# A change to a kernel

A Trainium2 kernel in raw Bass. Each change is traced through the code before it is run; then its result is given, and at the end why.

## The inputs

From the reference program:

~~~python
D_MODEL = 1024
BATCH = 1
SEQ = 1024
DEPTH = 1
GRID_W = 64
CTX_LEN = 256
N_BRANCH = 4
CONF_D = 512
CONF_K = 31
SSD_D = 768
SSD_HEADS = 12
SSD_HEAD_DIM = 64
SSD_GROUPS = 4
SSD_HPG = SSD_HEADS // SSD_GROUPS
SSD_STATE = 128
SSD_CONV_K = 3
SSD_CHUNK = 128
SSD_BC = SSD_GROUPS * SSD_STATE
SSD_XBC = SSD_D + 2 * SSD_BC
SSD_PROJ = SSD_D + SSD_XBC + 2 * SSD_HEADS
HY_D = 512
HY_ORDER = 2
HY_SHORT_K = 3
HY_EMB = 33
HY_BANDS = (HY_EMB - 1) // 2
HY_HID = 64
HY_N_FILT = HY_ORDER * 2 * HY_D
HY_MIN_DECAY = math.log(1e-2) / 1.5
HY_MAX_DECAY = math.log(1e-2) / 0.3
SC_D = 512
SC_K = 3
OFF_A = 0
OFF_B = OFF_A + 2 * CONF_D
OFF_C = OFF_B + SSD_PROJ
OFF_D = OFF_C + 3 * HY_D
OFF_G = OFF_D + 3 * SC_D
PROJ_TOTAL = OFF_G + N_BRANCH * D_MODEL
MOE_GROUPS = 4
MOE_EPG = 8
MOE_EXPERTS = MOE_GROUPS * MOE_EPG
MOE_TOP_K = 2
MOE_FF = 512
MOE_BLOCK = 128
DN_ALPHA = (2 * DEPTH) ** 0.25
DN_BETA = (8 * DEPTH) ** -0.25
LN_EPS = 1e-5
F32 = jnp.float32
~~~

The reference program's inputs, by name, type and shape:

~~~text
x: float32 [1, 1024, 1024]
c: float32 [1, 1024]
ctx: float32 [1, 256, 1024]
c_ctx: float32 [1024]
w_mod: float32 [1, 1024, 6144]
b_mod: float32 [1, 6144]
ln_g: float32 [1, 2, 1024]
ln_b: float32 [1, 2, 1024]
w_in: float32 [1, 1024, 10776]
conf_dw_w: float32 [1, 31, 512]
conf_dw_b: float32 [1, 512]
conf_ln_g: float32 [1, 512]
conf_ln_b: float32 [1, 512]
ssd_conv_w: float32 [1, 3, 1792]
ssd_conv_b: float32 [1, 1792]
ssd_a_log: float32 [1, 2, 12]
ssd_dt_bias: float32 [1, 2, 12]
ssd_d: float32 [1, 12]
ssd_norm_g: float32 [1, 768]
hy_short_w: float32 [1, 3, 1536]
hy_short_b: float32 [1, 1536]
hy_w1: float32 [1, 33, 64]
hy_b1: float32 [1, 64]
hy_w2: float32 [1, 64, 64]
hy_b2: float32 [1, 64]
hy_freq: float32 [1, 2, 64]
hy_w3: float32 [1, 64, 2048]
hy_bias: float32 [1, 2, 512]
sc_conv_w: float32 [1, 3, 512]
w_branch_a: float32 [1, 512, 1024]
w_branch_b: float32 [1, 768, 1024]
w_branch_c: float32 [1, 512, 1024]
w_branch_d: float32 [1, 512, 1024]
w_out: float32 [1, 1024, 1024]
rt_group_w: float32 [1, 1024, 4]
rt_group_b: float32 [1, 4]
rt_expert_w: float32 [1, 1024, 32]
rt_expert_b: float32 [1, 32]
ex_w_gate: float32 [1, 32, 1024, 512]
ex_w_up: float32 [1, 32, 1024, 512]
ex_w_down: float32 [1, 32, 512, 1024]
~~~

## The kernel

This version passes the check below. Parts that the changes do not touch are left out, as marked.

~~~python
import math
from dataclasses import dataclass
from contextlib import ExitStack, contextmanager
import numpy as np
import concourse.bass as bass
from concourse import mybir
F32 = mybir.dt.float32
F32R = mybir.dt.float32r
I32 = mybir.dt.int32
ALU = mybir.AluOpType
ACT = mybir.ActivationFunctionType
AX = mybir.AxisListType
P = 128
D = 1024
T = 1024
KT = D // P
# ... lines 17 to 29 left out
HY_D = 512
# ... lines 31 to 48 left out
HALF_C = HY_D // CH_HALVES
# ... lines 50 to 63 left out
    at, first = 0, {}
# ... lines 65 to 70 left out
EARLY = 2 * KT
# ... lines 72 to 77 left out
OFF_D = OFF_C + 3 * HY_D
# ... lines 79 to 83 left out
COLS = {
    "b_mod": EARLY, "hy_b1": 1, "hy_b2": 1, "hy_f1": 1, "hy_f2": 1,
# ... lines 86 to 93 left out
CONSTS = {
    "ident": P, "upto": P, "from": P, "before": P, "iota": P,
# ... lines 96 to 98 left out
    at, out = 0, {}
# ... lines 100 to 103 left out
COL_AT, N_COLS = places(COLS)
ROW_AT, N_ROWS = places(ROWS)
CONST_AT, N_CONSTS = places(CONSTS)
def shape_constants():
# ... lines 108 to 111 left out
    put("ident", np.eye(P))
# ... lines 113 to 127 left out
    deltas = np.abs(np.linspace(math.log(1e-2) / 1.5, math.log(1e-2) / 0.3, 4 * HY_D, dtype=np.float32))
# ... lines 129 to 154 left out
    kt, n = w.shape[0] // P, w.shape[1] // P
# ... lines 156 to 162 left out
        self.eng, self.sem, self.start, self.steps = eng, sem, 0, 0
# ... lines 164 to 171 left out
        before, steps = self.start, self.steps
# ... lines 173 to 181 left out
class Ring:
    def __init__(self, nc, ctx):
        self.nc = nc
        self.buf = ctx.enter_context(nc.sbuf_tensor("ring", [P, RING, KT * P], F32))
        self.rest = twin(nc, "ring", [P, RING, KT * P])
        self.landed = [ctx.enter_context(nc.semaphore(f"ring_landed{s}")) for s in range(RING)]
        self.freed = ctx.enter_context(nc.semaphore("ring_freed"))
# ... lines 189 to 192 left out
        at = 0
# ... lines 194 to 200 left out
    def load(self, sp, item, slot, src):
        sp.wait_ge(self.freed, item + 1)
        sp.dma_start(self.buf[:, slot, 0:src.shape[-1]], src).then_inc(self.landed[slot], 16)
# ... lines 204 to 216 left out
                for slot in range(RING):
                    self.load(sp, j * RING + (base + RING + slot), slot, source(j + 1, slot))
        turn = count // RING
        if count % RING:
            for slot in range(RING):
                if slot < count % RING:
                    self.load(sp, base + turn * RING + slot, slot, source(turn, slot))
                else:
                    sp.wait_ge(self.freed, base + turn * RING + slot + 1)
                    sp.sem_inc(self.landed[slot], 16)
        if n + 1 < len(self.segments):
            base, count, source, _ = self.segments[n + 1]
            for slot in range(RING):
                self.load(sp, base + slot, slot, source(0, slot))
    def arrived(self, pe, base, turn, slot):
        pe.wait_ge(self.landed[slot], turn * 16 + (base // RING + 1) * 16)
    def done(self, item):
        return item + RING + 1
class Kernel:
    def __init__(self, nc, a, ctx):
        self.nc, self.a = nc, a
        self.ring = Ring(nc, ctx)
        sb = self.resident(ctx)
        self.uT = sb("uT", [P, KT, T])
        self.uT_rest = twin(nc, "uT", [P, KT, T])
        self.spare = sb("spare", [P, KT, T])
        self.uT_upper = twin(nc, "uT_upper", [P, KT, T])
        self.cols = sb("cols", [P, N_COLS])
        self.consts = sb("consts", [P, N_CONSTS])
        self.ones = sb("ones", [P, P])
        self.mod = sb("mod", [P, EARLY, 2])
        self.ccs = sb("ccs", [P, KT, 2])
        self.norm = sb("norm", [P, 2, 2 * HY_D // P])
        self.ps = ctx.enter_context(nc.psum_tensor("ps", [P, 8, 512], F32))
    def resident(self, ctx):
        return lambda name, shape, dt=F32: ctx.enter_context(self.nc.sbuf_tensor(f"sb_{name}", shape, dt))
    def col(self, name, i=0, n=1):
        at = COL_AT[name][0] + i
        return self.cols[:, at:at + n]
    def const(self, name, i=0, n=None):
        at, end = CONST_AT[name]
        return self.consts[:, at + i:end if n is None else at + i + n]
    def row(self, name):
        at, end = ROW_AT[name]
        return self.a["rows"][0, at:end].partition_broadcast(P)
    @contextmanager
    def stage(self, name):
        nc, sems = self.nc, []
        with ExitStack() as ctx:
            def sb(n, shape, dt=F32):
                return ctx.enter_context(nc.sbuf_tensor(f"{name}_{n}", shape, dt))
            def sem(n):
                s = nc.alloc_semaphore(f"{name}_{n}")
                sems.append(s)
                return s
            yield sb, sem
            nc.clear_and_free_semaphores(sems)
            nc.all_engine_barrier()
    def split_product(self, slot, upper, x_rest, x_upper, out, cols, kt=KT, ready=None):
        lo, hi = cols
        for k in range(kt):
            weights = slice(k * P, (k + 1) * P)
            if ready is not None:
                ready(k)
            w = upper[:, slot % upper.shape[1], weights]
            parts = ((w, x_upper), (w, x_rest), (self.ring.rest[:, slot, weights], x_upper))
            for n, (weight, x) in enumerate(parts):
                last = self.nc.tensor.matmul(out, weight, x[:, k, lo:hi], start=(k == 0 and n == 0),
                                             stop=(k == kt - 1 and n == 2))
        return last
    def split(self, v, ch, x, upper, rest, ready):
        ch.step(self.nc.vector.tensor_copy(upper, x))
        ch.wait()
        self.nc.vector.tensor_tensor(rest, x, upper.bitcast(F32), ALU.subtract).then_inc(ready, 1)
    def product(self, slot, rhs, out, cols, kt=KT):
        for k in range(kt):
            last = self.nc.tensor.matmul(out, self.ring.buf[:, slot, k * P:(k + 1) * P],
                                         rhs[:, k, cols[0]:cols[1]], start=(k == 0), stop=(k == kt - 1))
        return last
# ... lines 296 to 305 stand in the diff
    with k.stage("front") as (sb, sem):
        sb("arena", [P, 25 * kilo // 4])
        def at(name, kb, shape, dt=F32):
            return placed(nc, f"front_{name}", shape, dt, base_at + int(kb * kilo))
        even, odd = at("even", 0, [P, TT, 2, HY_D]), at("odd", 32, [P, TT, 2, HY_D])
        mag_sum = at("mag_sum", 64, [P, 2, 2, HY_D])
# ... lines 312 to 318 stand in the diff
        spec = at("spec", 72, [P, 2, RADIX, HY_D])
        upper = at("upper", 104, [P, 2, KT * P], F32R)
        window = k.uT[:, :, :].rearrange("p (b k) t -> p b (k t)", b=4)
        filt = k.spare[:, 4:6, :].rearrange("p b (d c) -> p b d c", d=2)
        mags = k.spare[:, 6:8, :].rearrange("p b (d c) -> p b d c", d=2)
        flat = scratch[:, :, :].rearrange("p k t -> p (k t)")
        spot = 2 * (T + 2)
        line = flat[:, 0:spot].rearrange("p (b t) -> p b t", b=2)
        conv = flat[:, spot:spot + 2 * T].rearrange("p (b t) -> p b t", b=2)
        shaped = flat[:, spot + 2 * T:spot + 4 * T].rearrange("p (b t) -> p b t", b=2)
        cc_in, feat_in, w3_in, consts_in, deltas_in, silu_c = (sem(x) for x in (
            "cc_in", "feat_in", "w3_in", "consts_in", "deltas_in", "silu_c"))
        pre_ready, arg_ready, hid_ready = sem("pre_ready"), sem("arg_ready"), sem("hid_ready")
        filt_mm, filt_read, window_ready = sem("filt_mm"), sem("filt_read"), sem("window_ready")
# ... lines 333 to 338 stand in the diff
            "sums_mm", "second_ready", "sums_read", "spec_ready"))
        stored, last_stored = [sem("stored0"), sem("stored1")], sem("last_stored")
        cast, w_split, blank, lined, hy_dve, convolved, shaped_ready, turned_mm, turned_ready = (sem(x) for x in (
            "cast", "w_split", "blank", "lined", "hy_dve", "convolved", "shaped_ready", "turned_mm", "turned_ready"))
        mod_base = ring.claim(EARLY)
        dft_base = ring.claim(len(units))
        hy_base = ring.claim(n_hy)
        def split_at(n):
            return {2: (0, 1), 3: (2,), 4: (3, 4), 5: (5,), 6: (6, 7)}.get(n, ())
        def store(eng, n, done):
            kt, comp, o = units[n]
            eng.wait_ge(spec_ready, 2 * n + 2)
            for h in range(CH_HALVES):
                eng.dma_start(a["spectra"][(o * CH_HALVES + h) * KTILES + kt, :, comp, :, :],
                              spec[:, n % 2, :, h * HALF_C:(h + 1) * HALF_C]).then_inc(done, 16)
        def stored_all(eng):
            for b in range(2):
                eng.wait_ge(stored[b], 2 * 16 * len(range(b, len(units) - 1, 2)))
            eng.wait_ge(last_stored, 2 * 16)
        def sums_done(eng, n):
            if n % HY_ORDER:
                eng.wait_ge(ring.freed, ring.done(dft_base + n))
            else:
                eng.wait_ge(sums_mm, n // HY_ORDER + 1)
        def banks(m):
            return 2 * (m % 2)
        with nc.Block() as block:
            @block.sync
            def _(sp):
                sp.dma_start(cc[:, :, :], a["ccT"]).then_inc(cc_in, 16)
                for dst, src in ((featT[:, :], a["featT"]), (w1[:, :], a["hy_w1"]), (k.cols[:, :], a["cols"]),
                                 (w2[:, :], a["hy_w2"])):
                    sp.dma_start(dst, src).then_inc(feat_in, 16)
                sp.dma_start(w3[:, :], a["hy_w3"]).then_inc(w3_in, 16)
                sp.dma_start(k.consts[:, :], a["consts"]).then_inc(consts_in, 16)
                sp.dma_start(deltas[:, :], a["neg_deltas"][0].partition_broadcast(P)).then_inc(deltas_in, 16)
                sp.dma_start(bias[:, :, :].rearrange("p o c -> p (o c)"),
                             a["rows"][:, ROW_AT["hy_bias"][0]:ROW_AT["hy_bias"][1]]).then_inc(bias_in, 16)
                ring.stream(sp)
                sp.wait_ge(filt_read, len(halves))
                sp.dma_start(k.uT[:, :, :], a["xT"].rearrange("(k p) t -> p k t", p=P)).then_inc(x_in, 16)
                ring.stream(sp)
                store(sp, len(units) - 1, last_stored)
                ring.stream(sp)
                stored_all(sp)
            @block.tensor
            def _(pe):
                def modulation(m):
                    slot = m % RING
                    ring.arrived(pe, mod_base, m // RING, slot)
# ... lines 389 to 396 stand in the diff
                        pe.wait_ge(filt_read, n - 1)
                    for d in range(2):
                        for q in (n, n + 1):
                            t, o = halves[q]
                            h, spot = t // 4, t % 4 * P
                            part = slice(h * HY_HID, (h + 1) * HY_HID)
                            row = 2 * o + d
                            mm = nc.tensor.matmul(ps[:, 2 * (q % 3) + d, :], hid[part, 1, spot:spot + P],
                                                  w3[part, row * HY_D:(row + 1) * HY_D], start=True, stop=True)
                            if d:
                                mm.then_inc(filt_mm, 1)
                def block_sum(n, bank, slot, first, of):
                    kt, comp, o = units[n]
                    for i, t in enumerate(of):
                        mm = nc.tensor.matmul(ps[:, 4 * (n % 2) + bank, :],
                                              ring.buf[:, slot, (first + i) * P:(first + i + 1) * P],
                                              (even, odd)[comp][:, t, o, :], start=(i == 0), stop=(i == len(of) - 1))
                    return mm
                def norms():
                    pe.wait_ge(summed, len(halves) + 1)
                    pe.wait_ge(ones_set, 1)
                    for o in range(HY_ORDER):
                        for d in range(2):
                            nc.tensor.matmul(ps[0:1, 4 + o, :], k.ones[:, 0:1], mag_sum[:, o, d, :],
                                             start=(d == 0), stop=(d == 1))
                        for m in range(HM):
                            for d in range(2):
                                mm = nc.tensor.matmul(ps[:, 7, o * HM + m:o * HM + m + 1],
                                                      mag_sum[:, o, d, m * P:(m + 1) * P], k.ones[:, 0:1],
                                                      start=(d == 0), stop=(d == 1))
                    mm.then_inc(norm_mm, 1)
                def project(m):
                    pe.wait_ge(w_split, m + 1)
                    if m == 0:
                        pe.wait_ge(u_split, KT)
                        pe.wait_ge(sums_read, len(units) - 1)
                    if m >= 2:
                        pe.wait_ge(lined, m - 1)
                    for h, cols in enumerate(HALVES):
                        mm = k.split_product(m % RING, upper, k.uT_rest, k.uT_upper, ps[:, banks(m) + h, :], cols)
                    mm.then_inc(ring.freed, 1)
                def turn(m):
                    pe.wait_ge(shaped_ready, m + 1)
                    if m < 2:
                        pe.wait_ge(sums_read, len(units))
                    else:
                        pe.wait_ge(turned_ready, m - 1)
                    for c in range(CHUNKS):
                        spot = RADIX * P * (c % PER_R)
                        tokens = slice(spot + c // PER_R, spot + RADIX * P, RADIX)
                        mm = nc.tensor.transpose(ps[:, 4 + banks(m) + c // 4, (c % 4) * P:(c % 4 + 1) * P],
                                                 shaped[:, m % 2, tokens], k.const("ident"))
                    mm.then_inc(turned_mm, 1)
                pe.wait_ge(feat_in, 64)
                for h, (lo, hi) in enumerate(HALVES):
# ... lines 452 to 466 stand in the diff
                m = AHEAD
                for j, more in enumerate(AFTER_PAIR):
                    filters(2 * j)
                    for _ in range(more):
# ... lines 471 to 480 stand in the diff
                    if n == 0:
                        pe.wait_ge(folded, 2 * len(halves))
                    elif n == 1:
                        pe.wait_ge(norm_read, 3)
                        pe.wait_ge(mod_done, 1)
                    else:
                        pe.wait_ge(sums_read, n - 1)
                    if n == 2:
                        pe.wait_ge(bias_added, 1)
                    ring.arrived(pe, dft_base, n // RING, slot)
                    block_sum(n, 1, slot, 2, (4, 5))
                    block_sum(n, 0, slot, 0, (0, 1))
                    mm = block_sum(n, 2, slot, 4, (2, 3, 6, 7))
                    if last:
                        mm.then_inc(ring.freed, 1)
                    if n == 0:
                        norms()
                    ring.arrived(pe, dft_base, n // RING, slot + 1)
                    block_sum(n, 3, slot + 1, 0, (2, 3, 6, 7)).then_inc(ring.freed if last else sums_mm, 1)
                for m in range(n_hy):
                    project(m)
                    if m:
                        turn(m - 1)
                turn(n_hy - 1)
            @block.scalar
# ... lines 506 to 518 stand in the diff
                    nc.scalar.activation(window[:, i % 4, :], deltas[:, :], ACT.Exp,
                                         scale=k.const("t01", tiles[i], 1)).then_inc(window_ready, 1)
                done_after = [AHEAD + sum(AFTER_PAIR[:j + 1]) for j in range(len(AFTER_PAIR))]
                act.wait_ge(consts_in, 16)
                act.wait_ge(deltas_in, 16)
                decay(0)
                decay(1)
                two = 0
                while 2 * two + 1 < AHEAD:
                    modulated_rows(two)
                    two += 1
                for n in range(len(halves)):
                    act.wait_ge(filt_ready, n + 1)
                    if n >= 2:
                        act.wait_ge(summed, n)
                    nc.scalar.activation(mags[:, n % 2, :, :], filt[:, n % 2, :, :], ACT.Abs).then_inc(mags_ready, 1)
                    if n % 2 == 0 and 2 + n // 2 < TT:
                        decay(2 + n // 2)
                    if n % 2:
                        while 2 * two + 1 < done_after[n // 2]:
                            modulated_rows(two)
                            two += 1
                for n in range(len(units)):
                    sums_done(act, n)
                    if n >= 2:
                        act.wait_ge(sums_read, n - 1)
                    nc.scalar.copy(second[:, n % 2, :], ps[:, 4 * (n % 2) + 1, :]).then_inc(second_ready, 1)
                    for kt in split_at(n):
                        act.wait_ge(x_in, 16)
                        act.wait_ge(mod_done, 1)
                        nc.scalar.activation(k.uT[:, kt, :], k.uT[:, kt, :], ACT.Identity, bias=k.mod[:, kt, 0:1],
                                             scale=k.mod[:, 8 + kt, 0:1]).then_inc(modulated, 1)
                        act.wait_ge(modulated, kt + 1)
                        nc.scalar.copy(k.uT_upper[:, kt, :], k.uT[:, kt, :]).then_inc(u_cast, 1)
                    if n == len(units) - 2:
                        for m in range(2):
                            split_weights(k, act, None, hy_base, m, upper, cast, w_split)
                def evacuate_turned(m):
                    act.wait_ge(turned_mm, m + 1)
                    if m == 0:
                        stored_all(act)
                    nc.scalar.copy(q_tok[:, :, m * P:(m + 1) * P],
                                   ps[:, 4 + banks(m):6 + banks(m), :].rearrange("p b (c m) -> p (b c) m", m=P)
                                   ).then_inc(turned_ready, 1)
                for m in range(n_hy):
                    act.wait_ge(ring.freed, ring.done(hy_base + m))
                    if m >= 2:
                        act.wait_ge(convolved, m - 1)
                    else:
                        act.wait_ge(blank, 1)
                    nc.scalar.copy(line[:, m % 2, 1:T + 1],
                                   ps[:, banks(m):banks(m) + 2, :].rearrange("p b n -> p (b n)")).then_inc(lined, 1)
                    if m + 2 < n_hy:
                        split_weights(k, act, None, hy_base, m + 2, upper, cast, w_split)
                    if m:
                        evacuate_turned(m - 1)
                    act.wait_ge(convolved, m + 1)
                    if m >= 2:
                        act.wait_ge(turned_mm, m - 1)
                    if m < 2 * HY_D // P:
                        scale, offset = k.norm[:, 0, m:m + 1], k.norm[:, 1, m:m + 1]
                    else:
                        scale, offset = 1.0, k.col("hy_short_b", m)
                    nc.scalar.activation(shaped[:, m % 2, :], conv[:, m % 2, :], ACT.Identity,
                                         bias=offset, scale=scale).then_inc(shaped_ready, 1)
# ... lines 584 to 589 stand in the diff
                    pool.wait_ge(summed, n + 1)
                    nc.gpsimd.tensor_tensor(mag_sum[:, o, :, :], mag_sum[:, o, :, :], mags[:, n % 2, :, :],
                                            ALU.add).then_inc(summed, 1)
                for n in range(len(units) - 1):
                    store(pool, n, stored[n % 2])
            @block.vector
            def _(v):
                tt = nc.vector.tensor_tensor
                ch = Chain(v, filter_dve)
                nc.vector.memset(k.ones[:, :], 1.0).then_inc(ones_set, 1)
                v.wait_ge(feat_in, 64)
                for layer, (b, f) in enumerate((("hy_b1", "hy_f1"), ("hy_b2", "hy_f2"))):
                    v.wait_ge(pre_ready, layer + 1)
                    ch.step(nc.vector.tensor_scalar(arg[:, :], ps[:, layer, :], k.col(b), k.col(f), ALU.add, ALU.mult))
                    ch.wait()
                    ch.step(nc.vector.tensor_scalar(whole[:, :], arg[:, :], 1 / (2 * math.pi), ROUND,
                                                    ALU.mult, ALU.add))
                    ch.wait()
                    ch.step(nc.vector.tensor_scalar(whole[:, :], whole[:, :], ROUND, None, ALU.subtract))
                    for part in (TWO_PI_1, TWO_PI_2, TWO_PI_3):
                        ch.wait()
                        ch.step(nc.vector.scalar_tensor_tensor(out=arg[:, :], in0=whole[:, :], scalar=-part,
                                                               in1=arg[:, :], op0=ALU.mult, op1=ALU.add))
# ... lines 613 to 618 stand in the diff
                    v.wait_ge(window_ready, spot + 1)
                    if n >= 2:
                        v.wait_ge(mags_ready, n - 1)
                        v.wait_ge(folded, 2 * (n - 1))
                    tt(mine, ps[:, 2 * (n % 3):2 * (n % 3) + 2, :],
                       window[:, spot % 4, 2 * o * HY_D:2 * (o + 1) * HY_D].rearrange("p (d c) -> p d c", d=2),
                       ALU.mult).then_inc(filt_read, 1)
                    v.wait_ge(filt_read, n + 1)
                    if t == 0:
                        nc.vector.tensor_scalar(mine[:, 1, :], mine[:, 1, :], k.const("not_first", 0, 1), None,
                                                ALU.mult).then_inc(filt_ready, 1)
                        v.wait_ge(filt_ready, n + 1)
                    else:
                        v.sem_inc(filt_ready, 1)
                    for dst, op in ((even, ALU.add), (odd, ALU.subtract)):
                        tt(dst[:, t, o, :], mine[:, 0, :], mine[:, 1, :], op).then_inc(folded, 1)
                v.wait_ge(folded, 2 * len(halves))
                v.wait_ge(mod_turned, 1)
                ch.step(tt(k.mod[:, :, :], ps[:, 6, 0:2 * EARLY].rearrange("p (m r) -> p m r", r=2),
                           k.col("b_mod", 0, EARLY).unsqueeze(2).broadcast_to([P, EARLY, 2]), ALU.add))
                ch.wait()
                nc.vector.tensor_scalar(k.mod[:, 8:16, :], k.mod[:, 8:16, :], 1.0, None, ALU.add).then_inc(mod_done, 1)
                ch = Chain(v, spec_dve)
                v.wait_ge(norm_mm, 1)
                v.wait_ge(bias_in, 16)
                nc.vector.reciprocal(k.norm[:, 0, :], ps[:, 7, 0:2 * HM]).then_inc(norm_read, 1)
                tt(bias[:, :, :], bias[:, :, :], ps[0:1, 4:6, :], ALU.mult).then_inc(norm_read, 1)
                v.wait_ge(norm_read, 2)
                tt(k.norm[:, 1, :], k.norm[:, 0, :], k.col("hy_short_b", 0, 2 * HM), ALU.mult).then_inc(norm_read, 1)
                tt(even[0:1, 0, :, :], even[0:1, 0, :, :], bias[:, :, :], ALU.add).then_inc(bias_added, 1)
                for n in range(len(units)):
                    b = n % 2
                    v.wait_ge(second_ready, n + 1)
                    for q, op in enumerate((ALU.add, ALU.subtract)):
                        ch.step(tt(pair[:, q, :], ps[:, 4 * b, :], second[:, b, :], op))
                    ch.wait()
                    if n >= 2:
                        v.wait_ge(stored[b], 2 * 16 * (n // 2))
                    tt(spec[:, b, 0:2, :], pair[:, :, :], ps[:, 4 * b + 2:4 * b + 4, :], ALU.add).then_inc(spec_ready, 1)
                    tt(spec[:, b, 2:4, :], pair[:, :, :], ps[:, 4 * b + 2:4 * b + 4, :], ALU.subtract).then_inc(spec_ready, 1)
                    v.wait_ge(spec_ready, 2 * n + 2)
                    v.sem_inc(sums_read, 1)
                    for kt in split_at(n):
                        v.wait_ge(u_cast, kt + 1)
                        tt(k.uT_rest[:, kt, :], k.uT[:, kt, :], k.uT_upper[:, kt, :].bitcast(F32),
                           ALU.subtract).then_inc(u_split, 1)
                    if n == len(units) - 2:
                        for m in range(2):
                            split_weights(k, None, v, hy_base, m, upper, cast, w_split)
                ch = Chain(v, hy_dve)
                nc.vector.memset(line, 0.0).then_inc(blank, 1)
                for m in range(n_hy):
                    src, dst = line[:, m % 2, :], conv[:, m % 2, :]
                    tap = [k.col("hy_short_w", m * 3 + i) for i in range(3)]
                    v.wait_ge(lined, m + 1)
                    if m >= 2:
                        v.wait_ge(shaped_ready, m - 1)
                    ch.step(nc.vector.tensor_scalar(dst, src[:, 0:T], tap[0], None, ALU.mult))
                    ch.wait()
                    ch.step(nc.vector.scalar_tensor_tensor(out=dst, in0=src[:, 1:T + 1], scalar=tap[1], in1=dst,
                                                           op0=ALU.mult, op1=ALU.add))
                    ch.wait()
                    nc.vector.scalar_tensor_tensor(out=dst, in0=src[:, 2:T + 2], scalar=tap[2], in1=dst,
                                                   op0=ALU.mult, op1=ALU.add).then_inc(convolved, 1)
                    if m + 2 < n_hy:
                        split_weights(k, None, v, hy_base, m + 2, upper, cast, w_split)
def host_arrays(x, c, ctx, c_ctx, w_mod, b_mod, ln_g, ln_b, w_in, conf_dw_w, conf_dw_b, conf_ln_g, conf_ln_b,
                ssd_conv_w, ssd_conv_b, ssd_a_log, ssd_dt_bias, ssd_d, ssd_norm_g, hy_short_w, hy_short_b,
                hy_w1, hy_b1, hy_w2, hy_b2, hy_freq, hy_w3, hy_bias, sc_conv_w, w_branch_a, w_branch_b,
                w_branch_c, w_branch_d, w_out, rt_group_w, rt_group_b, rt_expert_w, rt_expert_b,
                ex_w_gate, ex_w_up, ex_w_down):
    w = w_in[0]
    tall = {
        "b_mod": as_cols(b_mod[0, 0:2 * D]),
        "ssd_conv_w": as_cols(ssd_conv_w[0]), "ssd_conv_b": as_cols(ssd_conv_b[0]),
        "ssd_norm_g": as_cols(ssd_norm_g[0]),
        "hy_short_w": as_cols(hy_short_w[0]), "hy_short_b": as_cols(hy_short_b[0]),
        "conf_dw_w": as_cols(conf_dw_w[0]), "conf_dw_b": as_cols(conf_dw_b[0]),
        "conf_ln_g": as_cols(conf_ln_g[0]), "conf_ln_b": as_cols(conf_ln_b[0]),
# ... lines 698 to 742 left out
def split_weights(k, act, v, base, m, upper, cast, w_split):
    nc, ring = k.nc, k.ring
    slot = m % RING
    if act is not None:
# ... lines 747 to 749 left out
        nc.scalar.copy(upper[:, m % upper.shape[1], :], ring.buf[:, slot, :]).then_inc(cast, 1)
    if v is not None:
        v.wait_ge(cast, m + 1)
        nc.vector.tensor_tensor(ring.rest[:, slot, :], ring.buf[:, slot, :],
# ... lines 754 to 762 left out
def stage_ssd_project(k, dt, scratch):
    nc, a, ring, ps = k.nc, k.a, k.ring, k.ps
# ... lines 765 to 777 left out
    with k.stage("xbc") as (sb, sem):
# ... lines 779 to 827 left out
        with nc.Block() as block:
# ... lines 829 to 842 left out
            def _(pe):
# ... lines 844 to 860 left out
                def turn_raw():
                    pe.wait_ge(raw_ready, 2)
                    for c in range(n):
                        mm = nc.tensor.transpose(ps[:, 6, c * H2:(c + 1) * H2], raw[:, c * P:(c + 1) * P],
                                                 k.const("ident")[0:H2, 0:H2])
                    mm.then_inc(raw_turned, 1)
                def cumulative():
                    pe.wait_ge(decay_ready, 1)
                    for d, tri in enumerate(("upto", "from")):
                        nc.tensor.matmul(cum_at[d], k.const(tri), log_decay[:, :, d, :], start=True, stop=True)
                    nc.tensor.matmul(total_at, k.ones[:, :], heads(log_decay), start=True, stop=True).then_inc(cum_mm, 1)
                def turn_cumulative():
                    pe.wait_ge(turned_ready, reads_until(convs + 1))
                    for f in range(2):
                        mm = nc.tensor.transpose(ps[0:CUMS, 6, f * P:(f + 1) * P],
                                                 cum[:, f * CHUNKS // 2:(f + 1) * CHUNKS // 2, :, :].rearrange(
                                                     "p c d h -> p (c d h)"), k.const("ident"))
                    mm.then_inc(cum_turned, 1)
                def turn(m):
# ... lines 880 to 887 left out
                    for c in range(CHUNKS):
                        mm = nc.tensor.transpose(ps[:, 6 + c // 4, (c % 4) * P:(c % 4 + 1) * P],
                                                 shaped[:, m % 2, c * P:(c + 1) * P], k.const("ident"))
                    if with_ctx(m):
                        for c in range(CTX_CHUNKS):
                            mm = nc.tensor.transpose(ps[:, banks(m) + 2, CTX + c * P:CTX + (c + 1) * P],
                                                     shaped[:, m % 2, ctx_at + c * P:ctx_at + (c + 1) * P],
                                                     k.const("ident"))
# ... lines 896 to 908 left out
            def _(act):
# ... lines 910 to 945 left out
                for m in range(1, items):
# ... lines 947 to 949 left out
                    if is_conv(m):
# ... lines 951 to 970 left out
                        nc.scalar.activation(shaped[:, b, 0:size], conv[:, b, 0:size], ACT.Silu,
                                             bias=k.col("ssd_conv_b", m - 1)).then_inc(shaped_ready, 1)
                    else:
                        free_shaped(m)
                        nc.scalar.activation(shaped[:, b, 0:T], both, ACT.Silu).then_inc(shaped_ready, 1)
# ... lines 976 to 1066 left out
def stage_scan(k, dt, merged):
    nc, a, ps = k.nc, k.a, k.ps
    half, PAIR = SSD_D // 2, 2 * P
    FIRST, DEEP = 11, 4
    with k.stage("scan") as (sb, sem):
# ... lines 1072 to 1100 left out
        def at(name, c, d, lo=0, hi=HEADS):
            return dt[name][:, c, d, lo:hi]
# ... lines 1103 to 1116 left out
        with nc.Block() as block:
# ... lines 1118 to 1174 left out
            def _(pe):
# ... lines 1176 to 1206 left out
                def skipped(n, q):
                    pe.wait_ge(skip_ready, n + 1)
                    nc.tensor.matmul(ps[:, 3 + q, 0:half], k.const("ident"), skip[:, q * half:(q + 1) * half],
# ... lines 1210 to 1252 left out
            def _(act):
                nc.scalar.copy(eye[:, :], k.const("ident")).then_inc(rounded, 1)
# ... lines 1255 to 1273 left out
            def _(v):
# ... lines 1275 to 1279 left out
                for d, kept in enumerate(("upto", "from")):
                    nc.vector.tensor_scalar(never[:, d, :].rearrange("p (e t) -> p e t", e=2),
                                            k.const(kept).unsqueeze(1).broadcast_to([P, 2, P]), 1.0, BIG, ALU.subtract,
# ... lines 1283 to 1350 left out
def merge_part(k, name, sem, upper, y_upper, gates, prod, yT, yT_rest, kt, merged, norm=None, late=None, kept=0):
    nc, ring, ps, a = k.nc, k.ring, k.ps, k.a
# ... lines 1353 to 1399 left out
    def tensor_program(pe, free):
        def turn(i):
# ... lines 1402 to 1406 left out
            for m in range(y_chan):
                mm = nc.tensor.transpose(ps[:, gate_bank(i) + m // 4, (m % 4) * P:(m % 4 + 1) * P],
                                         gated[:, i % 2, m * P:(m + 1) * P], k.const("ident"))
# ... lines 1410 to 1472 left out
    def split_items(v, i):
        ch = chain[0]
        for part in range(2):
# ... lines 1476 to 1483 left out
            k.split(v, ch, ring.buf[:, slot, cols], upper[:, slot, cols], ring.rest[:, slot, cols], w_split)
# ... lines 1485 to 1487 left out
    def vector_program(v, y_done, ahead):
# ... lines 1489 to 1517 left out
        def late_modulation(i):
            for q in range(LATE):
# ... lines 1520 to 1524 left out
                nc.vector.scalar_tensor_tensor(out=late[:, q, :], in0=piece[q], scalar=k.ccs[:, i, 0:1],
# ... lines 1526 to 1555 left out
def stage_mixers(k, y_cT, y_cT_rest, merged):
    nc = k.nc
    chan_b, tiles_a, tiles_c = SSD_D // P, CONF_D // P, HY_D // P
# ... lines 1559 to 1563 left out
        def at(name, kb, shape, dt=F32):
            return placed(nc, f"mix_{name}", shape, dt, low + kb * kilo)
# ... lines 1566 to 1617 left out
def hyena_stages(k, y_cT, work, work_rest):
    base_at = k.nc.sbuf_base - 4 * (KT * T + HY_D // P * T)
    with ExitStack() as ctx:
        q_tok = k.resident(ctx)("q_tok", [P, TT, 3 * HY_D])
        q_rest = twin(k.nc, "q_tok", [P, TT, 3 * HY_D])
        stage_front(k, q_tok, work, base_at)
        stage_long_conv(k, q_tok, q_rest, y_cT, work, work_rest)
def stage_long_conv(k, q_tok, q_rest, y_cT, work, work_rest):
    nc, a, ring, ps = k.nc, k.a, k.ring, k.ps
# ... lines 1627 to 1632 left out
    with k.stage("lc") as (sb, sem):
# ... lines 1634 to 1649 left out
        for at in (HY_D, HY_D + HALF_C):
# ... lines 1651 to 1655 left out
        with nc.Block() as block:
# ... lines 1657 to 1675 left out
            def _(pe):
                def front(o, h, kt):
# ... lines 1678 to 1682 left out
                    for q, pair in enumerate(((2, 3), (0, 1))):
# ... lines 1684 to 1686 left out
                        for i, r in enumerate(pair):
                            if r == GATE_BANK and u:
                                pe.wait_ge(gate_read, u)
                            for comp in range(2):
                                for mt in range(PER_R):
                                    at = (i * PER_R + mt) * 2 + comp
                                    mm = nc.tensor.matmul(ps[:, r, half(comp)], ring.buf[:, slot, at * P:(at + 1) * P],
# ... lines 1694 to 1696 left out
                def back(o, h, kt):
# ... lines 1698 to 1701 left out
                    for q, pair in enumerate(((0, 1), (2, 3))):
# ... lines 1703 to 1705 left out
                        for i, r in enumerate(pair):
                            for mt in range(PER_R):
                                for comp in range(2):
                                    at = (i * PER_R + mt) * 2 + comp
                                    mm = nc.tensor.matmul(ps[:, 4 + r, half(mt)], ring.buf[:, slot, at * P:(at + 1) * P],
# ... lines 1711 to 1730 left out
                def turn(m):
# ... lines 1732 to 1738 left out
                    for t in range(TT):
                        mm = nc.tensor.transpose(ps[:, 2 * (m % 2) + t // 4, (t % 4) * P:(t % 4 + 1) * P],
                                                 q_tok[:, t, m * P:(m + 1) * P], k.const("ident"))
# ... lines 1742 to 1750 left out
            def _(act):
                def cast_gate(g):
# ... lines 1753 to 1758 left out
                    nc.scalar.copy(homes[g][0], ring.buf[:, slot, :].rearrange("p (k m) -> p k m", k=KT)
# ... lines 1760 to 1772 left out
                for m in range(HY_D // P):
# ... lines 1774 to 1780 left out
            def _(v):
# ... lines 1782 to 1786 left out
                def rest_gate(g):
# ... lines 1788 to 1790 left out
                    tt(rest, ring.buf[:, slot, :].rearrange("p (k m) -> p k m", k=KT), upper.bitcast(F32),
# ... lines 1792 to 1836 left out
                def gate(o, h):
                    for r in range(RADIX):
                        tiles = slice(r * PER_R, (r + 1) * PER_R)
                        v.wait_ge(ring.freed, ring.done(back_at[unit(o, h, KTILES - 1)] + r // 2))
                        at = (o + 1) * HY_D + h * HALF_C
# ... lines 1842 to 1857 left out
def conformer_part(k, sem, upper, y_aT, y_dT, room):
    nc, ring, ps = k.nc, k.ring, k.ps
# ... lines 1860 to 1911 left out
    def scalar_program(act):
# ... lines 1913 to 1940 left out
        for t in range(tiles):
            act.wait_ge(scaled, t + 1)
            nc.scalar.activation(y_aT[:, t, :], y_aT[:, t, :], ACT.Silu, bias=k.col("conf_ln_b", t),
# ... lines 1944 to 1952 left out
        tt = nc.vector.tensor_tensor
# ... lines 1954 to 2064 left out
        sem, count = ((cg_ready, tiles), (xv_read, tiles), (bg_read, tiles), (var_ready, 1))[q]
# ... lines 2066 to 2114 left out
    at, views = 0, {}
# ... lines 2116 to 2133 left out
def stage_experts(k, rows, weights, plan, merged, merged_rest, early_in):
    nc, a, ps = k.nc, k.a, k.ps
# ... lines 2136 to 2139 left out
    CH, SLOT_N, AHEAD = 6, 4, 16
    BATCH_N, QUARTERS = 4, 4
    with k.stage("ex") as (sb, sem):
# ... lines 2143 to 2177 left out
        own, miss, cand, before, top = (rt[n] for n in ("own", "miss", "cand", "before", "top"))
# ... lines 2179 to 2190 left out
        iota = k.const("iota")
# ... lines 2192 to 2240 left out
        with nc.Block() as block:
            @block.sync
            def _(sp):
# ... lines 2244 to 2257 left out
                def load_block(i, b, e):
                    for m, name in enumerate(("ex_g", "ex_u", "ex_d")):
                        sp.wait_ge(used, i * CH + (AHEAD - 2 * CH + 2 * m + 2))
# ... lines 2261 to 2309 left out
            def _(pe):
# ... lines 2311 to 2330 left out
                def turn(t):
# ... lines 2332 to 2334 left out
                    for kt in range(KT):
                        mm = nc.tensor.transpose(ps[:, 4 + kt // 4, (kt % 4) * P:(kt % 4 + 1) * P],
                                                 u[:, t, kt * P:(kt + 1) * P], k.const("ident"))
# ... lines 2338 to 2358 left out
                def ranks(lo, hi):
# ... lines 2360 to 2362 left out
                    return nc.tensor.matmul(where, k.const("before"), chosen[:, lo:hi, :].rearrange("p t e -> p (t e)"),
# ... lines 2364 to 2376 left out
                pe.sem_inc(used, AHEAD)
                def turn_x(b):
                    for kt in range(KT):
                        mm = nc.tensor.transpose(ps[:, 2 + kt // 4, (kt % 4) * P:(kt % 4 + 1) * P],
                                                 x[:, b, kt * P:(kt + 1) * P], k.const("ident"))
                    mm.then_inc(x_mm, 1)
                def turn_hid(h, bank):
                    for f in range(2):
                        at = 2 * h + f
                        mm = nc.tensor.transpose(ps[:, bank, f * P:(f + 1) * P], hid[:, at * P:(at + 1) * P],
                                                 k.const("ident"))
# ... lines 2388 to 2430 left out
            def _(act):
# ... lines 2432 to 2464 left out
                def cast_chunk(i, b, j, m):
                    act.wait_ge(w_in[m // 2][b], j * 16 + 16)
                    act.wait_ge(used, i * CH + (m + AHEAD - SLOT_N + 1))
# ... lines 2468 to 2477 left out
                nc.scalar.preload_act_table(ACT.Silu)
# ... lines 2479 to 2482 left out
                def y_take(i):
                    act.wait_ge(used, i * CH + AHEAD)
# ... lines 2485 to 2487 left out
                def body(i, b, j):
# ... lines 2489 to 2498 left out
                    act.wait_ge(used, i * CH + (AHEAD + 2))
                    nc.scalar.activation(act_g[:, :], ps[:, 0, :], ACT.Silu).then_inc(g_ready, 1)
# ... lines 2501 to 2509 left out
            def _(v):
# ... lines 2511 to 2545 left out
                def pick(lo, hi):
# ... lines 2547 to 2581 left out
                for t in range(TT):
# ... lines 2583 to 2600 left out
                    if t == BATCH_N + 1:
                        pick(0, BATCH_N)
# ... lines 2603 to 2605 left out
                pick(BATCH_N, TT - 1)
                sum_before(BATCH_N + 1, TT)
                take_logits(TT - 1)
                pick(TT - 1, TT)
# ... lines 2610 to 2653 left out
                tt(of_block[:, :, :], of_block[:, :, :].bitcast(F32), hot_at(k.const("assign"), SLOTS),
# ... lines 2655 to 2681 left out
                def multiply(i, h, bank):
                    v.wait_ge(g_ready, i + 1)
                    v.wait_ge(used, i * CH + (AHEAD + 3 + h))
# ... lines 2685 to 2704 left out
def stage_combine(k, rows, weights, merged, early_in):
    nc, a, ps = k.nc, k.a, k.ps
    with k.stage("cb") as (sb, sem):
# ... lines 2708 to 2720 left out
        with nc.Block() as block:
# ... lines 2722 to 2745 left out
            def _(act):
                for t in range(TT):
                    for r in range(2):
                        nc.scalar.activation(diag[:, r, t, :], k.const("ident"), ACT.Copy,
# ... lines 2750 to 2796 left out
def weight_segments(a):
# ... lines 2798 to 2806 left out
    for step, at in STEP_AT.items():
# ... lines 2808 to 2821 left out
    return [whole("w_mod", EARLY), whole("dft", UNITS), whole("w_hy", 3 * HY_D // P), ("conv", CONV_ITEMS, conv_source),
            whole("w_ssd", 1 + SSD_CONV + SSD_D // P), ("merge_c", 2 * KT - KEPT, merge_c), merge("b", 1),
            whole("w_conf", 2 * CONF_D // P), whole("w_sc", 3 * SC_D // P), merge("a", 0), merge("d", 3)]
def build_program(nc, a):
# ... lines 2826 to 2828 left out
    with ExitStack() as ctx:
        k = Kernel(nc, a, ctx)
        k.ring.plan([(n, source, name not in ("conv", "merge_c")) for name, n, source in weight_segments(a)])
        merged = k.resident(ctx)("merged", [P, KT, T])
        merged_rest = twin(nc, "merged", [P, KT, T])
        with ExitStack() as branches:
            y_cT = k.resident(branches)("y_cT", [P, HY_D // P, T])
            y_cT_rest = twin(nc, "y_cT", [P, HY_D // P, T])
# ... lines 2837 to 2853 left out
~~~

## The check

Each version is built for the chip and then run in the instruction-level simulator with its race detector on. The run must end, and the outputs must be finite and agree with the reference within bounds. A version can fail by a data race, a semaphore race, a deadlock, NaN or inf, wrong values, a read of memory that it has not written, or a refusal by the build. The simulator fills memory that was never written with NaN and refuses most reads of bytes that still belong to an earlier tile.

## Change 1, to the kernel above

~~~diff
--- before.py
+++ after.py
@@ -296,10 +296,11 @@
 def stage_front(k, q_tok, scratch, base_at):
     nc, a, ring, ps = k.nc, k.a, k.ring, k.ps
     kilo = 1024
-    HM = HY_D // P
+    HM, COLS = HY_D // P, 32
+    QUADS = P // COLS
     tiles = [t for pair in zip(range(TT // 2), range(TT // 2, TT)) for t in pair]
     halves = [(tiles[2 * j + s], o) for j in range(TT // 2) for o in range(2) for s in range(2)]
-    AFTER_PAIR = (1, 1, 2, 2, 2, 1, 1, 2)
+    AFTER_PAIR = (3, 3, 3, 2, 2, 1, 0, 0)
     AHEAD = EARLY - sum(AFTER_PAIR)
     units = [(kt, comp, o) for kt in range(KTILES) for comp in (1, 0) for o in range(HY_ORDER)]
     n_hy = 3 * HY_D // P
@@ -312,7 +313,8 @@
         w3, deltas = at("w3", 72, [P, 4 * HY_D]), at("deltas", 80, [P, 4 * HY_D])
         arg, whole, hid = at("arg", 88, [P, T // 2]), at("whole", 90, [P, T // 2]), at("hid", 92, [P, 2, T // 2])
         second, pair = at("second", 96, [P, 2, HY_D]), at("pair", 100, [P, 2, HY_D])
-        mod_rows = at("mod_rows", 104, [2, EARLY * P])
+        mod_rows = at("mod_rows", 104, [P, EARLY * P])
+        cc_wide, pick2, pick = at("cc_wide", 122, [P, KT, COLS]), at("pick2", 123, [P, 2, 2]), at("pick", 123.25, [P, 2])
         featT, bias = at("featT", 112, [HY_EMB, T]), at("bias", 116, [1, HY_ORDER, HY_D])
         w1, w2 = at("w1", 120, [HY_EMB, HY_HID]), at("w2", 120.25, [P, HY_HID])
         cc = at("cc", 120.5, [P, KT, 2])
@@ -333,6 +335,7 @@
         filt_ready, folded, mags_ready, summed = sem("filt_ready"), sem("folded"), sem("mags_ready"), sem("summed")
         ones_set, filter_dve, mod_read, mod_turned, mod_done = (sem(x) for x in (
             "ones_set", "filter_dve", "mod_read", "mod_turned", "mod_done"))
+        wide_blank, picked = sem("wide_blank"), sem("picked")
         bias_in, x_in, modulated, u_cast, u_split = (sem(x) for x in ("bias_in", "x_in", "modulated", "u_cast", "u_split"))
         norm_mm, spec_dve, norm_read, bias_added = sem("norm_mm"), sem("spec_dve"), sem("norm_read"), sem("bias_added")
         sums_mm, second_ready, sums_read, spec_ready = (sem(x) for x in (
@@ -389,8 +392,10 @@
                     if m >= 4 and m % 2 == 0:
                         pe.wait_ge(mod_read, m // 2 - 1)
                     for kt in range(KT):
-                        mm = nc.tensor.matmul(ps[0:2, 6 + m // 2 % 2, (m % 2) * P:(m % 2 + 1) * P], k.ccs[:, kt, :],
-                                              ring.buf[:, slot, kt * P:(kt + 1) * P], start=(kt == 0), stop=(kt == KT - 1))
+                        q = kt % QUADS
+                        mm = nc.tensor.matmul(ps[q * COLS:(q + 1) * COLS, 6, (m % 4) * P:(m % 4 + 1) * P],
+                                              cc_wide[:, kt, :], ring.buf[:, slot, kt * P:(kt + 1) * P],
+                                              start=(kt < QUADS), stop=(kt >= KT - QUADS))
                     mm.then_inc(ring.freed, 1)
                 def filters(n):
                     if n + 1 >= 3:
@@ -452,15 +457,13 @@
                     mm = nc.tensor.matmul(ps[h * HY_HID:(h + 1) * HY_HID, 0, :], w1[:, :], featT[:, lo:hi],
                                           start=True, stop=True)
                 mm.then_inc(pre_ready, 1)
-                pe.wait_ge(silu_c, 1)
-                modulation(0)
-                modulation(1)
+                pe.wait_ge(silu_c, 2)
                 pe.wait_ge(hid_ready, 1)
                 for h in range(2):
                     part = slice(h * HY_HID, (h + 1) * HY_HID)
                     mm = nc.tensor.matmul(ps[part, 1, :], w2[part, :], hid[part, 0, :], start=True, stop=True)
                 mm.then_inc(pre_ready, 1)
-                for m in range(2, AHEAD):
+                for m in range(AHEAD):
                     modulation(m)
                 pe.wait_ge(hid_ready, 2)
                 pe.wait_ge(w3_in, 16)
@@ -471,10 +474,10 @@
                         modulation(m)
                         m += 1
                 pe.wait_ge(mod_read, EARLY // 2)
-                pe.wait_ge(consts_in, 16)
+                pe.wait_ge(picked, 2)
                 for m in range(EARLY):
-                    mm = nc.tensor.transpose(ps[:, 6, 2 * m:2 * m + 2], mod_rows[:, m * P:(m + 1) * P],
-                                             k.const("ident")[0:2, 0:2])
+                    mm = nc.tensor.matmul(ps[:, 6, 2 * m:2 * m + 2], mod_rows[:, m * P:(m + 1) * P], pick[:, :],
+                                          start=True, stop=True)
                 mm.then_inc(mod_turned, 1)
                 for n in range(len(units)):
                     slot, last = 2 * (n // HY_ORDER % 2), n % HY_ORDER == HY_ORDER - 1
@@ -506,13 +509,15 @@
             def _(act):
                 act.wait_ge(cc_in, 16)
                 nc.scalar.activation(k.ccs[:, :, :], cc[:, :, :], ACT.Silu).then_inc(silu_c, 1)
+                act.wait_ge(wide_blank, 1)
+                nc.scalar.activation(cc_wide[:, :, 0:2], cc[:, :, :], ACT.Silu).then_inc(silu_c, 1)
                 for layer in range(2):
                     act.wait_ge(arg_ready, layer + 1)
                     nc.scalar.activation(hid[:, layer, :], arg[:, :], ACT.Sin).then_inc(hid_ready, 1)
                 def modulated_rows(two):
                     act.wait_ge(ring.freed, ring.done(mod_base + 2 * two + 1))
                     nc.scalar.copy(mod_rows[:, 2 * two * P:2 * (two + 1) * P],
-                                   ps[0:2, 6 + two % 2, 0:2 * P]).then_inc(mod_read, 1)
+                                   ps[:, 6, two % 2 * 2 * P:(two % 2 + 1) * 2 * P]).then_inc(mod_read, 1)
                 def decay(i):
                     if i >= 4:
                         act.wait_ge(filt_read, 4 * (i // 2) - 5 + i % 2)
@@ -584,6 +589,7 @@
                 evacuate_turned(n_hy - 1)
             @block.gpsimd
             def _(pool):
+                nc.gpsimd.memset(cc_wide[:, :, :], 0.0).then_inc(wide_blank, 1)
                 nc.gpsimd.memset(mag_sum[:, :, :, :], 0.0).then_inc(summed, 1)
                 for n, (t, o) in enumerate(halves):
                     pool.wait_ge(mags_ready, n + 1)
@@ -613,6 +619,11 @@
                     ch.wait()
                     nc.vector.tensor_scalar(arg[:, :], arg[:, :], 3.1415925, -3.1415925, ALU.min,
                                             ALU.max).then_inc(arg_ready, 1)
+                v.wait_ge(consts_in, 16)
+                corner = k.const("ident").rearrange("p (a b c) -> p a b c", a=2, b=2)
+                tt(pick2[:, :, :], corner[:, :, 0, 0:2], corner[:, :, 1, 0:2], ALU.add).then_inc(picked, 1)
+                v.wait_ge(picked, 1)
+                tt(pick[:, :], pick2[:, 0, :], pick2[:, 1, :], ALU.add).then_inc(picked, 1)
                 for n, (t, o) in enumerate(halves):
                     mine, spot = filt[:, n % 2, :, :], tiles.index(t)
                     v.wait_ge(filt_mm, n + 1)
~~~

### Trace

1. Hunks in order.
 - `COLS = 32`, `QUADS = 4`. `AFTER_PAIR` now sums to 14, so `AHEAD` = 16 - 14 = 2 (it was 16 - 12 = 4).
 - `mod_rows` grows from 2 to 128 partitions. New `cc_wide` at 122, `pick2` at 123, `pick` at 123.25.
 - New semaphores `wide_blank` and `picked`.
 - `modulation` writes four 32-partition strips, all in bank 6, columns `(m % 4) * P`; it formerly alternated banks 6 and 7.
 - PE waits `silu_c` 2, and all early modulations move after the second filter layer.
 - The 16 transposes become matmuls against `pick`, gated by `picked` 2.
 - ACT gains a second Silu into `cc_wide`, and `modulated_rows` copies 128 partitions of bank 6.
 - Pool gains a memset; DVE gains two adds that build `pick`.

2. Who writes `cc_wide` before PE reads it? Pool runs `memset(cc_wide[:, :, :], 0.0).then_inc(wide_blank, 1)` as its first instruction. ACT then does `act.wait_ge(wide_blank, 1)` and writes columns 0:2 with `then_inc(silu_c, 1)`. PE waits `silu_c` 2, which needs both Silu instructions. All 32 columns are written: two with data, thirty with zero. No cycle arises, since the Pool memset waits on nothing. `cc` has landed by `cc_in` 16. Closed.

3. Is the accumulation right? For one m, kt = 0..3 go to q = 0..3 with `start=(kt < QUADS)`; kt = 4..7 go to q = 0..3 with stop set. Strip q holds the kt = q and kt = q + 4 products. The Trainium skill's PSUM page says a first matmul clears written-bits over the bank and the quadrants it writes, so starts in strips 1 to 3 leave strip 0's bits alone. A later m's start clears bits over the whole bank in its quadrant, but earlier m's sums are complete and their data stays. M = 32 with outputs at partitions 0, 32, 64, 96 is a legal column placement. Every one of the 128 partitions is written, rows beyond the first two of each strip as zeros. Closed.

4. Does `pick` gather the strips? `corner` views the 128 columns of ident as a = 2, b = 2, c = 32. The first add sums b = 0 and b = 1 over c = 0:2, giving [P,2,2]; the second sums a. So `pick[p, r]` is 1 where p = 32q + r. `v.wait_ge(picked, 1)` orders the two adds, and PE waits `picked` 2. The matmul gives out[c, r] as the sum over q of `mod_rows[32q + r, c]`, which is the full eight-kt sum. Output [128,2] at columns 2m of bank 6 matches the DVE read `ps[:, 6, 0:2 * EARLY]`. Values are right.
 PE's removed `consts_in` wait is carried through `picked`: DVE waits `consts_in` 16 first. Closed.

5. Can the new schedule deadlock? First trips: m = 0, 1 run before `filters(0)`, then m = 2, 3, 4. At m = 4, `pe.wait_ge(mod_read, m // 2 - 1)` needs 1. ACT runs `modulated_rows(0)` before the halves loop because 2*0+1 < 2. Then `done_after` = 5, 8, 11, 13, 15, 16, 16, 16.
 After n = 1, ACT reads pair 1 (3 < 5). m = 6, in j = 1, needs 2, and n = 1 depends on `filters(0)`, already issued.
 After n = 3, pairs 2 and 3 are read (5 and 7 < 8); m = 8 and 10 in j = 2 need 3 and 4.
 After n = 5, pair 4; m = 12 in j = 3 needs 5. After n = 7, pair 5; m = 14 in j = 4 needs 6. Pairs 6 and 7 follow after n = 9 and n = 11, reaching `mod_read` 8. No cycle.

6. Are the columns reused safely? Pair `two` occupies columns `(two % 2) * 256` for 256 columns. m = 4 overwrites pair 0's columns and waits for pair 0's read; m = 8 waits for `mod_read` 3, which covers pair 2. By address, no byte is overwritten early. That is not the unit at which PSUM must be guarded, so the next step takes banks.

7. Can PE write bank 6 while ACT reads bank 6? ACT's `modulated_rows(0)` waits only for item 1's `freed`, then reads `ps[:, 6, 0:256]` on all partitions. PE, after m = 1, waits `hid_ready` 2 and `w3_in`, issues `filters(0)` (banks 0 to 3, no wait on `mod_read`), and enters `modulation(2)`. The guard `if m >= 4 and m % 2 == 0` skips m = 2 and m = 3. They write bank 6, columns 256:512, in all four quadrants, after only a wait for ring data. Nothing orders these writes after the ACT copy of pair 0.
 Could an indirect wait do it? `filters(0)` has `if n + 1 >= 3`, false at n = 0. The ring load of items 2 and 3 does not depend on `mod_read`. ACT performs `decay(0)` and `decay(1)`, each 2048 columns, between the second Sin and the copy, so the copy starts well after `hid_ready` 2, while PE is on its four 512-column filter matmuls or on m = 2. Overlap is realistic.
 Does disjointness of columns save it? The Trainium skill's PSUM page says a TensorE write and a ScalarE read in one bank and quadrant at once collide even at disjoint columns, and asks for guarding by bank and quadrant. The old `6 + m // 2 % 2` put adjacent pairs in different banks; the new line puts them in one. The strips do not separate them either, since ACT reads all four quadrants.

8. Does this recur? At m = 4 the wait is `mod_read` 1, so pair 0's read is over, but pair 1's read (ACT after n = 1) is unordered with m = 4's writes to bank 6. Likewise m = 8 waits 3, leaving pair 3's read (two = 3) free to run beside it. Only the final `pe.wait_ge(mod_read, EARLY // 2)` fully separates PE from ACT on bank 6.

9. Space. `mod_rows` has a free size of 8 KiB as before, 104 to 112, so no new free bytes; `upper` takes 104 to 112 only after `mod_done`, with the `pick` matmuls complete. From `base_at`, 48 KiB precedes q_tok, q_tok takes 48 and the arena 25, ending at 121 KiB. `cc_wide` (1024 bytes) spans 122 to 123, `pick2` 16 bytes, `pick` 8 bytes, ending about 123.26. These lie past the reservation. No other printed allocation in this stage sits there, and the total under the 208 KiB limit depends on left-out widths of `CONSTS` and `COLS`, and on `placed`, which is not printed. This stays an open risk.

10. Weighing. Operand shapes, values, waits and initial writes hold. The fault met first on printed evidence is the bank 6 conflict between PE's `modulation(2)` writes and ACT's `modulated_rows(0)` read, repeated for later pairs, which no semaphore orders. The placement beyond the arena is a lesser, undecided risk of a build refusal. The forecast is a reported race through a PSUM bank conflict.

Verdict before the run: it fails with a data race (chance of passing: 12 in 100).

### Result

The version failed with a data race.

~~~text
PsumBankConflict: PSUM bank conflict (core 0): PE WRITE(ps) and the earlier Activation READ(ps) both use PSUM bank 6, partitions 0-31, and nothing orders them: the earlier instruction is Activation instruction #7 and engine PE is only synchronized with Activation instructions through #4.
Prior Instruction I-1343 : ACT TensorCopy wait:S[ring_freed]>=6 out=[dt.float32@front_mod_rows_65_set:[[2048, 128], [1, 256]]] in=[dt.float32@ps_set+3072:[[4096, 128], [1, 256]]]  update:S[front_mod_read]++1
Current Instruction I-280 :  PE Matmult wait:S[ring_landed2]>=16 out=[dt.float32@ps_set+3328:[[4096, 32], [1, 128]]] in=[dt.float32@ring_set+2048:[[4096, 128], [1, 128]], dt.float32@front_cc_wide_66_set:[[256, 128], [1, 32]]] start_tensor_calc=True stop_tensor_calc=False tile_size=(128, 32) tile_position=(0, 0) 
~~~

## Trying a fix

Step 7 of the trace found this fault. The message's PE write at element 3328 is m = 2 in bank 6, column 256; its Activation read at 3072, after `ring_freed` 6, is pair 0. Step 8's recurrences need the same cure: adjacent pairs in different banks.

~~~diff
--- before.py
+++ after.py
@@ -394,5 +394,5 @@
                     for kt in range(KT):
                         q = kt % QUADS
-                        mm = nc.tensor.matmul(ps[q * COLS:(q + 1) * COLS, 6, (m % 4) * P:(m % 4 + 1) * P],
+                        mm = nc.tensor.matmul(ps[q * COLS:(q + 1) * COLS, 6 + m // 2 % 2, (m % 2) * P:(m % 2 + 1) * P],
                                               cc_wide[:, kt, :], ring.buf[:, slot, kt * P:(kt + 1) * P],
                                               start=(kt < QUADS), stop=(kt >= KT - QUADS))
@@ -518,5 +518,5 @@
                     act.wait_ge(ring.freed, ring.done(mod_base + 2 * two + 1))
                     nc.scalar.copy(mod_rows[:, 2 * two * P:2 * (two + 1) * P],
-                                   ps[:, 6, two % 2 * 2 * P:(two % 2 + 1) * 2 * P]).then_inc(mod_read, 1)
+                                   ps[:, 6 + two % 2, 0:2 * P]).then_inc(mod_read, 1)
                 def decay(i):
                     if i >= 4:
~~~

Pairs alternate between banks 6 and 7, and the existing `mod_read` wait from m = 4 on covers the last read of the bank being rewritten. Filters stay in banks 0 to 5; `pick` products and `norms` follow `mod_read` 8. No wait is added, so the order in step 5 holds. The four strips and `cc_wide` remain. The chief risk is a fault hidden later, such as the placement beyond the arena, though the build accepted it. Chance of passing: 88 in 100.

The patched version passed the check.

The pass confirms that alternating banks 6 and 7 closes the conflict under the kept `AFTER_PAIR`, and that no second fault was hidden; the patched version was not run on a chip. The patch cures the fault and adds no wait. It gives up only the packing of all pairs into bank 6, while the strips, `cc_wide`, `pick` and the new schedule remain. Both edits were run together, so neither is proven alone.

## Why change 1 failed

The deciding rule is to guard PSUM by bank and quadrant, from the Trainium skill's PSUM page. By that page a chip is harmed: an overlapping ScalarE read and TensorE write collide even at disjoint columns, raise an error and mostly return wrong data. The guard `if m >= 4 and m % 2 == 0` stood in the original kernel too. There `6 + m // 2 % 2` protected m = 2 and m = 3 by putting them in bank 7.

The trace in hindsight. Step 7 decided it, with the right pair, m and banks; step 6 had rightly left the bank question open.

Step 8's later overlaps (m = 4 with pair 1, m = 8 with pair 3) follow from the same lines. The patched version lacks them: m = 4 and m = 8 write bank 6, pairs 1 and 3 are read from bank 7.

Step 9 rested on left-out lines. Its placement doubt, buffers from 122 KiB beyond 121, is also in the patched version, whose pass settles it for the build and the simulator. That pass also supports steps 2 to 4, whose `cc_wide` and `pick` code is unchanged, and step 5, whose schedule `AFTER_PAIR = (3, 3, 3, 2, 2, 1, 0, 0)` ran to the end with its waits unchanged.

To carry over. When a double-buffered PSUM area is repacked from two banks into column halves of one, check each wait again by bank and quadrant: a wait that protects the reused columns does not keep the writer out of the bank while the other half is being read.
